# A change to a kernel

A Trainium2 kernel in raw Bass. Each change is traced through the code before it is run; then its result is given, and at the end why.

## The inputs

From the reference program:

~~~python
D_MODEL = 1024
BATCH = 1
SEQ = 256
DEPTH = 2
D_MIX = 1024
M_HEADS = 4
M_HEAD_DIM = 96
M_WIDTH = M_HEADS * M_HEAD_DIM
M_CHUNK = 128
CONV_WIDTH = 4
A_HEADS = 6
A_NOPE = 64
A_ROPE = 32
A_QK_DIM = A_NOPE + A_ROPE
A_V_DIM = 64
A_WIDTH = A_HEADS * A_V_DIM
A_Q_RANK = 256
A_KV_RANK = 128
ROPE_THETA = 10000.0
Q_BLOCK = 128
C_GROUPS = 4
C_GROUP_DIM = 64
C_WIDTH = C_GROUPS * C_GROUP_DIM
C_CHUNK = 128
IN_SIZES = (M_WIDTH, M_WIDTH, M_WIDTH, M_WIDTH, M_HEADS, M_HEADS,
            A_Q_RANK, A_KV_RANK, A_ROPE, C_WIDTH, C_WIDTH)
D_IN = 4 * M_WIDTH + 2 * M_HEADS + A_Q_RANK + A_KV_RANK + A_ROPE + 2 * C_WIDTH
N_GROUPS = 4
EXPERTS_PER_GROUP = 8
N_EXPERTS = N_GROUPS * EXPERTS_PER_GROUP
TOP_K = 2
D_EXPERT = 256
MOE_BLOCK = 256
EPS = 1e-6
DEPTH_2 = 1
HEAD_DIM = 64
N_HEADS_MOBA = 8
N_HEADS_SB = 8
WIDTH_MOBA = N_HEADS_MOBA * HEAD_DIM
WIDTH_SB = N_HEADS_SB * HEAD_DIM
MOBA_BLOCK = 256
MOBA_TOPK = 3
MOBA_Q_CHUNK = 16
SB_Q_BLOCK = 128
REL_BUCKETS = 32
def setup_inputs(seed=0):
    out = dict(first_inputs(seed))
    for name, value in second_inputs(seed + 1).items():
        if name != "x":
            out[name + "_2"] = value
    return out
def setup_inputs(seed=0):
    import zlib
    import numpy as np
    out = dict(_drawn_inputs(seed))
    spreads = {}
    factors = {'m_conv_b': 3.403,
     'a_q_norm': 4.251,
     'a_q_head_norm': 4.554,
     'a_k_head_norm': 3.703,
     'c_v_norm': 8.0,
     'mix_out_norm': 3.014,
     'ffn_norm': 2.776,
     'b_group': 7.808,
     'b_expert': 4.423,
     'norm_w_2': 8.0,
     'merge_gate_b_2': 41.656,
     'q_norm_w_2': 8.0,
     'k_norm_w_2': 8.0,
     'rel_bias_2': 5.98}
    for name, (base, spread) in spreads.items():
        noise = np.random.default_rng([zlib.crc32(name.encode()), seed]).standard_normal(out[name].shape)
        drawn = base * np.exp(spread * noise) if base else spread * noise
        out[name] = jnp.asarray(drawn.astype(out[name].dtype))
    for name, factor in factors.items():
        out[name] = (out[name] * factor).astype(out[name].dtype)
    return out
~~~

## The kernel

This version passes the check below. Parts that the changes do not touch are left out, as marked.

~~~python
from contextlib import ExitStack
import concourse.bass as bass
import numpy as np
from concourse import mybir
F32 = mybir.dt.float32
BF16 = mybir.dt.bfloat16
I32 = mybir.dt.int32
ALU = mybir.AluOpType
ACT = mybir.ActivationFunctionType
AX = mybir.AxisListType
P = 128
SEQ = 256
NT = SEQ // P
D = 1024
KD = D // P
DEPTH = 2
EPS = 1e-6
NEG = -1e30
N_GROUPS, PER_GROUP = 4, 8
NE = N_GROUPS * PER_GROUP
# ... lines 21 to 30 stand in the diff
FFN_AT = 11
M_HEADS, M_DIM = 4, 96
# ... lines 33 to 42 left out
SLOT = 4096
RING = 6
# ... lines 45 to 56 left out
def step_tiles(h):
    def pieces(first, last):
        out = []
        while first < last:
            stop = min(last, (first // KD + 1) * KD)
            out.append((TILES[first // KD], first % KD, stop - first // KD * KD))
            first = stop
# ... lines 64 to 69 left out
def second_banks():
# ... lines 71 to 81 left out
    for h in range(S_HEADS + 1):
        if h < S_HEADS:
            uses += [(f"z{h}", 4 + h % 2), (f"sc{h}", 6 + h % 2)]
        front, behind = step_tiles(h)
# ... lines 86 to 133 left out
    def __init__(self, eng, sem, base=0):
        self.eng, self.sem, self.n = eng, sem, base
# ... lines 136 to 141 left out
def program(nc, io, out, mixer=True, second=True):
    with ExitStack() as ctx:
        def sb(name, shape, dt=F32):
            return ctx.enter_context(nc.sbuf_tensor(name, shape, dt))
        def sem(name):
            return ctx.enter_context(nc.semaphore(name))
        bank = [ctx.enter_context(nc.psum_tensor(f"bank{b}", [P, HALF], F32)) for b in range(8)]
        ring = [sb(f"ring{s}", [P, SLOT]) for s in range(RING)]
        x = sb("x", [P, NT, D])
        consts = sb("consts", [P, sum(w for _, w in CONST_WIDTHS)])
        const = {}
        at = 0
# ... lines 154 to 157 left out
        late = ctx.enter_context(nc.sbuf_tensor("arena", [P, ARENA], F32))
        def place(at, *shape):
            n = 1
            for w in shape:
                n *= w
            assert at + n <= ARENA, (at, shape)
            v = late[:, at:at + n]
            if len(shape) == 2:
                return v.rearrange("p (a b) -> p a b", b=shape[1])
# ... lines 167 to 180 stand in the diff
        overint = sb("overint", [1, DEPTH, CELLS_OVER + 1], I32)
        cos_sin = sb("cos_sin", [P, 2, NT, ROPE // 2])
        square = place(0, D)
        at = [D]
        def nxt(*shape):
# ... lines 186 to 189 left out
            return place(at[0] - n, *shape)
# ... lines 191 to 214 left out
        tables = nxt(2, 3 * PAIRS).rearrange("p a (n q) -> p a n q", n=3)
        rows_at = nxt(PAIRS).bitcast(I32)
# ... lines 217 to 219 left out
        store_at = nxt(PAIRS).bitcast(I32)
        store_work = nxt(2, PAIRS)
        x_rows = nxt(2, D)
        xg = nxt(2, KD, P)
        silu = nxt(2, DE)
        hidden = nxt(2, DE)
# ... lines 226 to 231 stand in the diff
        a_square = place(NT * (M_WIDTH + C_WIDTH), NT, A_WIDTH)
        at[0] = 2 * M_HEADS * (3 + SEQ)
# ... lines 234 to 236 left out
        v_square = place(decay_at, NT, C_WIDTH)
# ... lines 238 to 242 left out
        conv_rows = place(kv_at, 2 * M_WIDTH)
        cb_rows = place(kv_at + 2 * M_WIDTH, P)
        gain_rows = place(kv_at + 2 * M_WIDTH + P, P)
        head_gain_rows = place(kv_at + 2 * M_WIDTH + 2 * P, QK_DIM)
# ... lines 247 to 250 left out
        prob = place(square_at, 2, 3 * P)
        probT = place(square_at + 6 * P, 2, 3 * P)
# ... lines 253 to 271 left out
        rope_work = place(square_at, 4, NT * A_HEADS, ROPE // 2)
        conv_w = nxt(2 * M_HEADS, 5)
        cb = nxt(C_GROUPS)
        gainT = nxt(FFN_AT + KD)
# ... lines 276 to 288 left out
        head_sums = nxt(80)
        head_rstd = nxt(80)
# ... lines 291 to 296 stand in the diff
        s_qk = nxt(NT, 2 * S_WIDTH)
        s_o = place(at[0] - 2 * NT * S_WIDTH, 2, NT * S_WIDTH).rearrange("p a (t n) -> p a t n", t=NT)
# ... lines 299 to 302 left out
        s_gates = nxt(NT, 2 * D)
        s_square = place(gl_at, 2 * S_WIDTH)
        s_rel = place(gl_at + 2 * S_WIDTH, 33)
        s_relT = place(gl_at + 2 * S_WIDTH + 64, S_HEADS)
        s_f = place(gl_at + 2 * S_WIDTH + 128, 384)
# ... lines 308 to 310 left out
        past_neg, past_add = place(late_at, SEQ), place(late_at + SEQ, SEQ)
        buckets = place(late_at + 2 * SEQ, 384)
        s_log = nxt(2, 3 * P)
        s_probT = nxt(2, 3 * P)
        s_prob = spare[:, 0:6 * P].rearrange("p (a n) -> p a n", a=2)
# ... lines 316 to 319 left out
        at[0] = second_end
# ... lines 321 to 373 left out
        s_gate_ready = sem("s_gate_ready")
# ... lines 375 to 382 stand in the diff
            plan, totals = bank_plan(MIXER_BANKS, totals)
            plans.append(plan)
        plan2, _ = bank_plan(second_banks(), totals)
        unit2, used2 = {}, [0] * RING
        for i, name in enumerate(SECOND_UNITS):
            used2[i % RING] += 1
            unit2[name] = (i % RING, used2[i % RING])
# ... lines 390 to 393 left out
        def copied(eng, plan, *names):
            for name in names:
                b, n = plan[name]
                eng.wait_ge(drained[b], n)
# ... lines 398 to 401 left out
        def unit_view(s, w):
            return ring[s][:, 0:KD * w].rearrange("p (k n) -> p k n", n=w)
# ... lines 404 to 413 left out
        logits_done = sem("logits_done")
# ... lines 415 to 418 left out
        rows_landed = [sem(f"rows_landed{b}") for b in range(2)]
        LAYER_ROWS = 16 * (PAIRS // 2)
# ... lines 421 to 425 left out
        tables_made = sem("tables_made")
# ... lines 427 to 433 stand in the diff
        PAIR_SEMS = ("turn_done", "gathered", "xg_ready", "up_done", "silu_ready",
                     "hidden_ready", "turned_ready", "down_done", "y_ready", "vec")
        def pair_sems(tag):
            return {n: sem(f"{tag}_{n}") for n in PAIR_SEMS}
        main = pair_sems("main")
# ... lines 439 to 441 left out
        extra_rows = [sem(f"over{l}_rows_landed") for l in range(DEPTH)]
        extra_landed = [[sem(f"over{l}_landed{par}") for par in range(2)] for l in range(DEPTH)]
        extra_freed = [[sem(f"over{l}_freed{par}") for par in range(2)] for l in range(DEPTH)]
        UP_LO, UP_HI, DOWN = (2, 5), (3, 0), (4, 1)
        of_pair = [1, 1, 0, 0, 0, 1]
        over_land = [[extra_landed[l][par] for par in of_pair] for l in range(DEPTH)]
        over_wait = [[extra_freed[l][par] for par in of_pair] for l in range(DEPTH)]
# ... lines 449 to 462 stand in the diff
        y_store = nc.dram_tensor("y_store", [2 * SEQ + 1, D], F32, kind="Internal").ap()
        y_back = [xf[:, :, :, :].rearrange("p t k i -> p t (k i)"),
                  xfT[:, :, :].rearrange("p k s -> p (k s)").rearrange("p (t d) -> p t d", t=NT)]
# ... lines 466 to 468 left out
        def _(sp):
# ... lines 470 to 473 left out
            for half in range(2):
                c0, c1 = UNIT_COLS[2]
                sp.dma_start(unit_view(2, c1 - c0)[:, 4 * half:4 * half + 4, :],
                             io["w_in"][0, half * HALF:(half + 1) * HALF, c0:c1].rearrange("(k p) n -> p k n", p=P))\
# ... lines 478 to 499 stand in the diff
                small(conv_rows[0:4, :], io["m_conv_w"][l])
# ... lines 501 to 503 left out
                small(gain_rows[FFN_AT:FFN_AT + KD, :], io["ffn_norm"][l].rearrange("(k p) -> k p", p=P))
# ... lines 505 to 523 left out
            for l in range(DEPTH):
                if mixer:
                    for s in UNIT_ORDER:
# ... lines 527 to 534 left out
                        sp.wait_ge(freed[s], l * layer_uses[s] + 1)
                        sp.dma_start(unit_view(s, c1 - c0),
                                     io["w_in"][l, :, c0:c1].rearrange("(k p) n -> p k n", p=P))\
                          .then_inc(landed[s], 16)
# ... lines 539 to 544 left out
                                 const["zeros"].unsqueeze(1).broadcast_to([P, 16, SEQ])).then_inc(y_zeroed, 16)
                    for s in range(2):
# ... lines 547 to 566 stand in the diff
                    for s in range(RING):
                        sp.wait_ge(freed[s], (l + 1) * layer_uses[s] + 1)
                    with sp.Fori(0, n_over) as j:
# ... lines 570 to 576 stand in the diff
            if second:
                def unit(name, src):
                    s, n = unit2[name]
                    sp.wait_ge(freed[s], DEPTH * layer_uses[s] + n)
                    k = src.shape[0] // P
                    sp.dma_start(ring[s][:, :].rearrange("p (k n) -> p k n", k=k),
                                 src.rearrange("(k p) n -> p k n", p=P)).then_inc(landed[s], 16)
# ... lines 584 to 586 left out
                for name in SECOND_UNITS[0:RING]:
# ... lines 588 to 601 left out
                sp.dma_start(xf[:, :, :, :].rearrange("p t k i -> p (t k i)"),
                             io["merge_gate_b_2"].broadcast_to([P, 2 * D])).then_inc(loaded_merge_bias, 16)
# ... lines 604 to 613 left out
            last = PER * DEPTH + (1 if second else 0)
            for t in range(NT):
                sp.wait_ge(x_tile_ready if t == 0 else x_ready, last)
# ... lines 617 to 619 left out
        def _(pool):
# ... lines 621 to 645 left out
            for l in range(DEPTH):
                m = PER * l
                if mixer:
# ... lines 649 to 676 left out
                    pool.tensor_tensor(w_router[:, :, :], w_router[:, :, :], gainT[:, FFN_AT:].unsqueeze(2)
                                       .broadcast_to([P, KD, N_GROUPS + NE]), ALU.mult).then_inc(router_ready, 1)
# ... lines 679 to 702 left out
                rstd_of(stats[:, 8:9], stats[:, 0:1], D, rstd_ready)
                pool.wait_ge(squares, 5 * l + 4)
                step(pool.tensor_scalar(stats[:, 1:2], stats[:, 1:2], 1.0 / D, EPS, ALU.mult, ALU.add))
# ... lines 706 to 708 left out
                step(pool.tensor_scalar(stats[:, 9:10], stats[:, 2:3], 1.0 / D, stats[:, 1:2], ALU.mult, ALU.add))
                power(stats[:, 9:10], rstd_ready)
                step(pool.memset(x_rows[:, 1, :], 0.0))
                def fetch(pair, at, land):
                    pool.indirect_dma_start(x_rows[:, pair % 2, :], None, x_store,
                                            bass.IndirectOffsetOnAxis(at[:, pair:pair + 1], 0),
                                            bounds_check=last_row, oob_is_err=False).then_inc(land, 16)
                def scatter(pair):
                    pool.indirect_dma_start(y_store, bass.IndirectOffsetOnAxis(store_at[:, pair:pair + 1], 0),
# ... lines 718 to 721 left out
                for pair in range(PAIRS):
                    if pair >= 2:
                        pool.wait_ge(main["gathered"], 2 * (l * PAIRS + pair - 1))
# ... lines 725 to 731 stand in the diff
                pool.wait_ge(over_ready, l + 1)
                n_over = pool.value_load(overint[0:1, l, CELLS_OVER:CELLS_OVER + 1], min_val=0, max_val=2)
                with pool.If(n_over > 0):
                    pool.wait_ge(main["gathered"], 2 * (l + 1) * PAIRS)
                    pool.wait_ge(extra_slots[l], OVER_PAIRS + 1)
                    for pair in range(OVER_PAIRS):
                        if pair >= 2:
                            pool.wait_ge(extra[l]["gathered"], 2 * (pair - 1))
                        fetch(pair, over_rows_at, extra_rows[l])
                        pool.wait_ge(extra_rows[l], 16 * (pair + 1))
# ... lines 742 to 748 left out
        def _(pe):
            def gather(half, buf, S, dst, release=None):
                for i in range(4):
                    k = 4 * half + i
                    ins = pe.transpose(dst[:, i * P:(i + 1) * P],
                                       x_rows[:, buf, :].rearrange("p (i k) -> p k i", k=KD)[:, k, :], ident)
                    if release is not None and i == 0:
                        ins.then_inc(release, 1)
                ins.then_inc(S["gathered"], 1)
            def add_rows(par, n, release=None, stop=False):
                for t in range(NT):
                    ins = pe.matmul(bank[2 * t + n][:, :], hot[:, par, t * P:(t + 1) * P],
                                    out_rows[:, par, n * HALF:(n + 1) * HALF], start=False, stop=stop,
                                    skip_group_check=True)
                    if release is not None and t == 0:
                        ins.then_inc(release, 1)
                return ins
            def close_banks(l):
                q = (l + 1) * PAIRS - 1
                for t in range(NT):
                    for n in range(2):
                        if t == 0:
                            pe.wait_ge(main["y_ready"], 2 * q + n + 3)
                        ins = pe.matmul(bank[2 * t + n][:, :], hot[:, 1, t * P:(t + 1) * P],
# ... lines 773 to 785 stand in the diff
                    for k in range(4):
                        for e in range(2):
                            at = CELL * e
# ... lines 789 to 809 stand in the diff
                                       hidden[:, par, :].rearrange("p (f c) -> p c f", c=2)[:, c, :], ident)
# ... lines 811 to 817 stand in the diff
                    for c in range(2):
                        for e in range(2):
                            ins = pe.matmul(bank[5 + n][CELL * e:CELL * (e + 1), :],
                                            turned[:, par, c, CELL * e:CELL * (e + 1)],
# ... lines 822 to 832 stand in the diff
                    pe.matmul(bank[b][:, :], zeros[:, 0:P], zeros, start=True, stop=False, skip_group_check=True)
            def add_zeros(n):
                for i in range(n):
                    pe.matmul(bank[i % 4][:, :], zeros[:, 0:P], zeros, start=False, stop=False, skip_group_check=True)
            for s in range(RING):
                pe.nop().then_inc(freed[s], 1)
# ... lines 839 to 857 left out
            def mix(l):
# ... lines 859 to 867 left out
                def lands(s, n):
                    pe.wait_ge(landed[s], l * layer_lands[s] + 16 * n)
                def token_unit(u, name, t, k0=0, k1=KD, release=None):
# ... lines 871 to 879 left out
                    for k in range(k0, k1):
                        ins = pe.matmul(dst[:, 0:w], xfT[:, k, t * P:(t + 1) * P], unit_view(u, w)[:, k, :],
                                        start=(k == 0), stop=(k == KD - 1))
                        if release is not None and k == 0:
                            ins.then_inc(freed[release], 1)
                    if k1 == KD:
                        done(ins, name)
                def head_unit(u, i, name, release=None):
                    dst = open_bank(name)
                    lands(u, 1)
                    for h in range(2):
                        for k in range(KD):
# ... lines 892 to 894 left out
                            if release is not None and h == 0 and k == 0:
                                ins.then_inc(freed[release], 1)
# ... lines 897 to 1039 left out
                rows = xf[:, :, :, :].rearrange("p t k i -> p t (k i)")
# ... lines 1041 to 1047 left out
                def project(t, n, ks, first=False, last=False):
# ... lines 1049 to 1052 left out
                    for k in ks:
# ... lines 1054 to 1056 left out
                        if first and t == 0 and n == 0 and k == ks[0]:
                            ins.then_inc(freed[5], 1)
                        if ks[0] == 3 and t == 1 and n == 1 and k == ks[0]:
                            ins.then_inc(freed[0], 1)
# ... lines 1061 to 1129 left out
                def turn_raw(t, half):
                    copied(pe, plan, f"out{2 * t + half}")
                    for i in range(4):
                        at = (4 * half + i) * P
                        ins = pe.transpose(bank[2 * t + half][:, i * P:(i + 1) * P], x[:, t, at:at + P], ident)
                        if t == 1 and half == 0 and i == 0:
                            ins.then_inc(freed[1], 1)
                    ins.then_inc(xf_turned, 1)
                def router_logits(t):
# ... lines 1139 to 1144 left out
                    ins.then_inc(logits_done, 1)
# ... lines 1146 to 1156 left out
            for l in range(DEPTH):
# ... lines 1158 to 1167 left out
                def by_slot(dst, hot, values, kinds):
                    for e in range(2):
                        for t in range(NT):
                            for i in range(2):
                                ins = pe.matmul(dst[CELL * e:CELL * (e + 1), 0:kinds * PAIRS], hot[:, t, i, 0:CELL],
# ... lines 1173 to 1179 left out
                q0 = l * PAIRS
                pe.wait_ge(exp_wanted, l + 1)
                pe.wait_ge(rows_landed[0], l * LAYER_ROWS + 16)
                for half in range(2):
                    gather(half, 0, main, bank[4 + 2 * half])
                pe.wait_ge(gates_ready, 2 * l + 1)
                for e in range(2):
                    for t in range(NT):
                        pe.matmul(bank[7][CELL * e:CELL * (e + 1), 2 * PAIRS:3 * PAIRS], lane_hot_bf[:, t, 0, :],
                                  pick[:, t, 0, :].rearrange("p (q e) -> p e q", e=2)[:, e, :],
# ... lines 1190 to 1211 stand in the diff
                    for par in range(2):
                        pe.nop().then_inc(extra_freed[l][par], 1)
# ... lines 1214 to 1221 left out
                    pe.wait_ge(extra_rows[l], 16)
                    for half in range(2):
# ... lines 1224 to 1232 stand in the diff
                    add_rows(1, 0, stop=True)
                    add_rows(1, 1, stop=True).then_inc(extra_sums[l], 1)
                with pe.Else():
                    pe.nop()
            def last_block():
# ... lines 1238 to 1244 left out
                def unit(name, cols):
                    s, n = unit2[name]
                    pe.wait_ge(landed[s], DEPTH * layer_lands[s] + 16 * n)
                    return ring[s][:, :].rearrange("p (k n) -> p k n", n=cols)
                behind = []
                def give_back(ins):
                    if behind:
                        ins.then_inc(freed[unit2[behind.pop()][0]], 1)
                def token_tile(u, t, first=False, k0=0, k1=KD):
                    dst = bank[plan[f"{u}{t}"][0]] if k0 else open_bank(f"{u}{t}")
                    w = ring[unit2[u][0]][:, :].rearrange("p (k n) -> p k n", n=HALF) if k0 else unit(u, HALF)
# ... lines 1256 to 1399 left out
        def _(act):
            step = Chain(act, act_step)
            def expert_pair(par, q, S, gone=None):
                act.wait_ge(S["up_done"], q + 1)
                act.activation(silu[:, par, :], bank[5][:, 0:DE], ACT.Silu, scale=tables[:, par, 2, 0:1])\
                   .then_inc(S["silu_ready"], 1)
                if gone is not None:
                    act.wait_ge(scattered[par], gone)
                for n in range(2):
                    act.wait_ge(S["down_done"], 2 * q + (n + 1))
                    act.activation(out_rows[:, par, n * HALF:(n + 1) * HALF], bank[5 + n][:, :], ACT.Copy)\
                       .then_inc(S["y_ready"], 1)
# ... lines 1412 to 1584 left out
            for l in range(DEPTH):
                if mixer:
                    norm_turn(l)
                    mix(l)
                act.wait_ge(exp_wanted, l + 1)
# ... lines 1590 to 1604 stand in the diff
                    S = extra[l]
                    act.wait_ge(extra_slots[l], OVER_PAIRS + 1)
                    with act.Fori(0, n_over) as j:
                        for par in range(2):
                            expert_pair(par, 2 * j + par, S)
                with act.Else():
                    act.nop()
            def last_block():
# ... lines 1613 to 1619 left out
                for a, u in enumerate(("qa", "ka")):
                    for t in range(NT):
                        copy_out(f"{u}{t}", s_qk[:, t, a * S_WIDTH:(a + 1) * S_WIDTH], whole, scale=rstd[t])
                for a, u in enumerate(("va", "vb")):
                    for t in range(NT):
                        copy_out(f"{u}{t}", s_v[:, a, t, :], whole, scale=rstd[t])
                for a, kind in enumerate("qk"):
# ... lines 1627 to 1679 left out
        def _(dve):
            step = Chain(dve, vec_step)
            PAIR_LINKS, HOT_LINKS = 1, 2
            LAYER_LINKS = SCATTERED * PAIR_LINKS + (PAIRS - SCATTERED) * HOT_LINKS
# ... lines 1684 to 1689 left out
            def expert_pair(par, q, S, links, more=True, by_hot=False):
                link = Chain(dve, S["vec"], links)
                now, after = tables[:, par, :, :], tables[:, 1 - par, :, :]
                if by_hot:
                    link.note(dve.tensor_scalar(hot[:, par, :], tokens, now[:, 0, 0:1], None, ALU.is_equal))
                link(dve.tensor_copy(after[:, :, 0:PAIRS - 1], now[:, :, 1:PAIRS]))
                dve.wait_ge(S["silu_ready"], q + 1)
                dve.scalar_tensor_tensor(hidden[:, par, :], silu[:, par, :], tables[:, par, 1, 0:1],
                                         bank[5][:, DE:2 * DE], ALU.mult, ALU.mult)\
                   .then_inc(S["hidden_ready"], 1)
                dve.wait_ge(S["turn_done"], q + 1)
                dve.tensor_copy(turned[:, par, :, :], bank[7][:, 0:2 * P].rearrange("p (c s) -> p c s", c=2))\
                   .then_inc(S["turned_ready"], 1)
                if par == 0 or more:
                    gain_half(0, q + 1, S, bank[4], 1 - par)
                    gain_half(1, q + 1, S, bank[4 if by_hot else 3], 1 - par)
            def choose(l, t):
# ... lines 1707 to 1710 left out
                dve.wait_ge(logits_done, 2 * l + t + 1)
# ... lines 1712 to 1793 left out
            def overflow(l):
                count = position[:, NT, :]
                cells, ahead, total = over[:, 0, :], over[:, 1, :], over[:, 2, :]
# ... lines 1797 to 1811 left out
                last = total[:, NE - 1:NE]
# ... lines 1813 to 1857 left out
            def mix(l):
                plan = plans[l]
                hd = slice(0, M_DIM)
                rows = xf[:, :, :, :].rearrange("p t k i -> p t (k i)")
# ... lines 1862 to 1988 left out
                rows = xf[:, :, :, :].rearrange("p t k i -> p t (k i)")
# ... lines 1990 to 2038 left out
                def denominator(t, src):
                    last = src[:, :, M_DIM:].rearrange("p h o -> p (h o)")
# ... lines 2041 to 2086 left out
                dve.tensor_copy(counts_bf[:, 0, :], const["before"])
# ... lines 2088 to 2107 left out
            dve.nop().then_inc(main["y_ready"], 2)
# ... lines 2109 to 2111 left out
            for l in range(DEPTH):
# ... lines 2113 to 2118 left out
                q0 = l * PAIRS
                finish_route(l)
                for half in range(2):
                    gain_half(half, q0, main, bank[4 + 2 * half], 0)
                dve.wait_ge(tables_made, 2 * l + 2)
                step(dve.tensor_copy(tables[:, 0, 1:3, :], bank[7][:, 0:2 * PAIRS].rearrange("p (n q) -> p n q", n=2)))
                dve.nop().then_inc(gates_ready, 1)
                step(dve.scalar_tensor_tensor(store_work[:, 0, :], bank[7][:, 2 * PAIRS:3 * PAIRS], -float(SEQ),
# ... lines 2127 to 2141 stand in the diff
                                more=(pair < PAIRS - 1), by_hot=(pair >= SCATTERED))
                dve.wait_ge(read_back, 32 * (l + 1))
# ... lines 2144 to 2147 left out
                with dve.If(n_over > 0):
                    S = extra[l]
# ... lines 2150 to 2157 left out
                    for pair in range(OVER_PAIRS):
                        if pair:
                            dve.wait_ge(extra_sums[l], pair)
                        link(dve.tensor_scalar(lane_over, slot_of, -float(CELL * NE + P * pair), None, ALU.add))
# ... lines 2162 to 2190 left out
            def last_block():
                plan = plan2
                rows = xf[:, :, :, :].rearrange("p t k i -> p t (k i)")
# ... lines 2194 to 2345 left out
    io = {name: nc.dram_tensor(f"in_{name}", a.shape, mybir.dt.from_np(a.dtype), kind="ExternalInput").ap()
          for name, a in arrays.items()}
# ... lines 2348 to 2352 left out
~~~

## The check

Each version is built for the chip and then run in the instruction-level simulator with its race detector on. The run must end, and the outputs must be finite and agree with the reference within bounds. A version can fail by a data race, a semaphore race, a deadlock, NaN or inf, wrong values, a read of memory that it has not written, or a refusal by the build. The simulator fills memory that was never written with NaN and refuses most reads of bytes that still belong to an earlier tile.

## Change 1, to the kernel above

~~~diff
--- before.py
+++ after.py
@@ -21,10 +21,12 @@
 DE = 256
 CELL = 64
 PAIRS = NE // 2
-ARENA = 19340
+ARENA = 20364
+MIXER_END = ARENA - 1024
 CELLS_OVER = 8
 FIRST_CONSTS = P + 1
 SCATTERED = PAIRS - 3
+LOOPED = 5
 TURN_BANKS = ((4, 5), (6, 7))
 OVER_PAIRS = CELLS_OVER // 2 + 1
 NO_TOKEN = 256.0
@@ -167,14 +169,15 @@
             if len(shape) == 3:
                 return v.rearrange("p (a b c) -> p a b c", b=shape[1], c=shape[2])
             return v
-        spare = sb("spare", [P, D])
+        spare = place(MIXER_END, D)
         gain_cols = sb("gain_cols", [P, DEPTH + 1, KD])
         rstd_row = spare[:, 6 * P:6 * P + SEQ]
         w_router = sb("w_router", [P, KD, N_GROUPS + NE])
         router_bias = sb("router_bias", [P, N_GROUPS + NE])
-        xf = sb("xf", [P, NT, KD, P])
+        xfs = sb("xfs", [P, 2 * NT * D])
+        xf = xfs[:, 0:NT * D].rearrange("p (t k i) -> p t k i", t=NT, k=KD)
         rawT = xf[:, :, :, :].rearrange("p t k i -> p (t k i)").rearrange("p (k s) -> p k s", k=KD)
-        xfT = sb("xfT", [P, KD, SEQ])
+        xfT = xfs[:, NT * D:].rearrange("p (k s) -> p k s", k=KD)
         stats = sb("stats", [P, 16])
         row_gain_in = sb("row_gain", [P, KD])[:, :]
         positions = sb("positions", [P, NT], I32)
@@ -226,6 +229,7 @@
         turned = nxt(2, 2, P)
         out_rows = nxt(2, D)
         biased = nxt(NT, NE)
+        once_at = at[0]
         conv_raw = place(0, 2 * M_HEADS, 3 + SEQ)
         m_square = place(0, NT, M_WIDTH)
         c_square = place(NT * M_WIDTH, NT, C_WIDTH)
@@ -291,6 +295,7 @@
         soft = nxt(A_HEADS, 2, NT)
         soft_square = nxt(A_HEADS, NT)
         second_end = at[0]
+        assert second_end <= MIXER_END and once_at + 2 * SLOT <= ARENA
         at[0] = 0
         s_v = nxt(2, NT * S_WIDTH).rearrange("p a (t n) -> p a t n", t=NT)
         s_z = nxt(2, NT * S_WIDTH).rearrange("p a (t n) -> p a t n", t=NT)
@@ -375,8 +380,12 @@
         s_o_ready = sem("s_o_ready")
         s_gates_in = sem("s_gates_in")
         s_rows = sem("s_rows")
+        ONCE = (RING, RING + 1, RING + 2)
+        homes = [r[:, :] for r in ring] + [place(once_at, SLOT), place(once_at + SLOT, SLOT), xfs[:, :]]
         landed = [sem(f"landed{s}") for s in range(RING)]
-        freed = [sem(f"freed{s}") for s in range(RING)]
+        landed_once = [sem("landed_once_up"), sem("landed_once_down")]
+        landed += [landed_once[0], landed_once[0], landed_once[1]]
+        freed = [sem(f"freed{s}") for s in range(RING)] + [None] * len(ONCE)
         PER = 2 if mixer else 1
         plans, totals = [], [0] * 8
         for _ in range(DEPTH):
@@ -427,7 +436,6 @@
         rows_known = sem("rows_known")
         stored = sem("stored")
         y_zeroed = sem("y_zeroed")
-        store_known = sem("store_known")
         scattered = [sem(f"scattered{par}") for par in range(2)]
         SCATTERS = [(SCATTERED + 1 - par) // 2 for par in range(2)]
         read_back = sem("read_back")
@@ -449,14 +457,16 @@
         over_free = [{s: extra_freed[l][of_pair[s]] if s in DOWN else None for s in range(RING)}
                      for l in range(DEPTH)]
         OVER_BYTES = 160
-        mixer_uses = [2 if s < 2 else 1 for s in range(RING)] if mixer else [0] * RING
-        layer_uses = [b + PAIRS // 2 for b in mixer_uses]
-        pair_bytes = [32 if s in DOWN else 64 for s in range(RING)]
-        layer_lands = [16 * b + PAIRS // 2 * n for b, n in zip(mixer_uses, pair_bytes)]
+        SETS = tuple(zip(UP_LO, UP_HI, DOWN))
+        mixer_uses = [2 if s < 2 else 1 for s in range(RING)] + [0] * len(ONCE)
+        pair_uses = [PAIRS // 2 if s in SETS[0] else 1 if s in ONCE else PAIRS // 2 - 1 for s in range(RING + len(ONCE))]
+        layer_uses = [b + n for b, n in zip(mixer_uses, pair_uses)]
+        pair_bytes = [128 if s in ONCE[0:2] else 32 if s in DOWN or s == ONCE[2] else 64 for s in range(RING + len(ONCE))]
+        layer_lands = [16 * b + u * n for b, u, n in zip(mixer_uses, pair_uses, pair_bytes)]
         def up_view(s):
-            return ring[s][:, :].rearrange("p (e w k f) -> p e w k f", e=2, w=2, k=KD // 2)
+            return homes[s].rearrange("p (e w k f) -> p e w k f", e=2, w=2, k=KD // 2)
         def down_view(s):
-            return ring[s][:, :].rearrange("p (e c n) -> p e c n", e=2, c=2)
+            return homes[s].rearrange("p (e c n) -> p e c n", e=2, c=2)
         if second:
             skew = nc.dram_tensor("skew", [P, S_HEADS, 384], F32, kind="Internal").ap()
         x_store = nc.dram_tensor("x_store", [SEQ, D], F32, kind="Internal").ap()
@@ -478,22 +488,24 @@
                   .then_inc(loaded_half if half == 0 else landed[2], 16)
                 if half == 0:
                     sp.dma_start(x[:, 1, :], io["x"][0, P:2 * P, :]).then_inc(loaded_x[1], 16)
-            def load_pair(l, par, experts, lands, frees, used, first_rows=None):
-                for h, s in ((0, UP_LO[par]), (1, UP_HI[par])):
-                    if h == 1 and par == 1 and first_rows is not None:
-                        sp.wait_ge(rows_landed[0], first_rows)
+            def load_up(l, half, s, experts, lands, frees, used):
+                if frees[s] is not None:
                     sp.wait_ge(frees[s], used(s))
-                    for w, name in ((0, "w1"), (1, "w3")):
-                        for i, e in enumerate(experts):
-                            src = io[name][l, bass.ds(e, 1)].rearrange(
-                                "o (p k) f -> p (o k f)", p=P)[:, h * 1024:(h + 1) * 1024]
-                            sp.dma_start(up_view(s)[:, i, w].rearrange("p k f -> p (k f)"), src)\
-                              .then_inc(lands[s], 16)
-                s = DOWN[par]
-                sp.wait_ge(frees[s], used(s))
+                for w, name in ((0, "w1"), (1, "w3")):
+                    for i, e in enumerate(experts):
+                        src = io[name][l, bass.ds(e, 1)].rearrange(
+                            "o (p k) f -> p (o k f)", p=P)[:, half * 1024:(half + 1) * 1024]
+                        sp.dma_start(up_view(s)[:, i, w].rearrange("p k f -> p (k f)"), src).then_inc(lands[s], 16)
+            def load_down(l, s, experts, lands, frees, used):
+                if frees[s] is not None:
+                    sp.wait_ge(frees[s], used(s))
                 for i, e in enumerate(experts):
                     src = io["w2"][l, bass.ds(e, 1)].rearrange("o (p c) n -> p (o c n)", p=P)
                     sp.dma_start(down_view(s)[:, i].rearrange("p c n -> p (c n)"), src).then_inc(lands[s], 16)
+            def load_pair(l, slots, experts, lands, frees, used):
+                for half in range(2):
+                    load_up(l, half, slots[half], experts, lands, frees, used)
+                load_down(l, slots[2], experts, lands, frees, used)
             def mixer_loads(l):
                 def small(dst, src):
                     sp.dma_start(dst, src).then_inc(loaded_mixer, 16)
@@ -547,20 +559,30 @@
                         sp.wait_ge(freed[s], l * layer_uses[s] + 2)
                         sp.dma_start(unit_view(s, HALF), io["w_out"][l, :, s * HALF:(s + 1) * HALF].rearrange(
                             "(k p) n -> p k n", p=P)).then_inc(landed[s], 16)
-                last = PAIRS // 2 - 1
-                with sp.Fori(0, last) as j:
-                    for par in range(2):
-                        load_pair(l, par, [4 * j + 2 * par, 4 * j + (2 * par + 1)], landed, freed,
-                                  lambda s: j + (l * layer_uses[s] + mixer_uses[s] + 1), l * LAYER_ROWS + 16)
-                for par in range(2):
-                    if par:
+                def use(n):
+                    return lambda s: n + (l * layer_uses[s] + mixer_uses[s] + 1)
+                first, second_pair, third = [[2 * pair, 2 * pair + 1] for pair in range(3)]
+                load_pair(l, SETS[0], first, landed, freed, use(0))
+                load_up(l, 0, SETS[1][0], second_pair, landed, freed, use(0))
+                copied(sp, plans[l], "yTa0", "yTa1")
+                for half in range(2):
+                    load_up(l, half, ONCE[half], third, landed, freed, use(0))
+                sp.wait_ge(rows_landed[0], l * LAYER_ROWS + 16)
+                load_up(l, 1, SETS[1][1], second_pair, landed, freed, use(0))
+                load_down(l, SETS[1][2], second_pair, landed, freed, use(0))
+                sp.wait_ge(logits_done, 2 * l + 2)
+                load_down(l, ONCE[2], third, landed, freed, use(0))
+                with sp.Fori(0, LOOPED) as j:
+                    for n in range(2):
+                        load_pair(l, SETS[n], [4 * j + (6 + 2 * n), 4 * j + (7 + 2 * n)], landed, freed, use(j + 1))
+                for pair in range(PAIRS - 3, PAIRS):
+                    if pair == PAIRS - 1:
                         for a in range(2):
                             sp.wait_ge(scattered[a], 16 * SCATTERS[a] * (l + 1))
                         for choice in range(2):
                             sp.dma_start(y_back[choice], y_store[choice * SEQ:(choice + 1) * SEQ, :]
                                          .rearrange("(t p) d -> p t d", p=P)).then_inc(read_back, 16)
-                    load_pair(l, par, [4 * last + 2 * par, 4 * last + 2 * par + 1], landed, freed,
-                              lambda s: last + l * layer_uses[s] + mixer_uses[s] + 1)
+                    load_pair(l, SETS[1 - pair % 2], [2 * pair, 2 * pair + 1], landed, freed, use((pair - 1 + pair % 2) // 2))
                 sp.wait_ge(over_ready, l + 1)
                 n_over = sp.value_load(overint[0:1, l, CELLS_OVER:CELLS_OVER + 1], min_val=0, max_val=2)
                 with sp.If(n_over > 0):
@@ -570,7 +592,7 @@
                         for par in range(2):
                             experts = [sp.value_load(overint[0:1, l, bass.ds(4 * j + (2 * par + i), 1)],
                                                      min_val=0, max_val=NE - 1) for i in range(2)]
-                            load_pair(l, par, experts, over_land[l], over_wait[l], lambda s: j + 1)
+                            load_pair(l, SETS[par], experts, over_land[l], over_wait[l], lambda s: j + 1)
                     sp.wait_ge(extra_sums[l], OVER_PAIRS + 1)
                 with sp.Else():
                     sp.nop()
@@ -725,7 +747,7 @@
                     fetch(pair, rows_at, rows_landed[pair % 2])
                     if pair == 3:
                         pool.wait_ge(y_zeroed, 16 * (l + 1))
-                        pool.wait_ge(store_known, l + 1)
+                        pool.wait_ge(main["hidden_ready"], l * PAIRS + 1)
                     if pair >= 3:
                         pool.wait_ge(main["y_ready"], 2 * (l * PAIRS + pair - 3) + 4)
                         scatter(pair - 3)
@@ -773,13 +795,14 @@
                                         out_rows[:, 1, n * HALF:(n + 1) * HALF],
                                         start=False, stop=True, skip_group_check=True)
                         if t == 0 and n == 0:
-                            ins.then_inc(freed[DOWN[1]], 1)
+                            ins.then_inc(freed[SETS[0][2]], 1)
                         else:
                             ins.then_inc(acc_done, 2 if t == 0 else 1)
-            def expert_pair(par, q, S, land, free, lands, fetched, rows, more=True, add=False, open_acc=False):
+            def expert_pair(par, q, S, slots, land, free, lands, fetched, rows, more=True, add=False, open_acc=False,
+                            behind=None, own=False):
                 ahead = par == 0 or more
                 pe.wait_ge(S["y_ready"], 2 * q + 1)
-                for h, s in ((0, UP_LO[par]), (1, UP_HI[par])):
+                for h, s in enumerate(slots[0:2]):
                     pe.wait_ge(land[s], lands(s))
                     pe.wait_ge(S["xg_ready"], 2 * q + (h + 1))
                     view = up_view(s)
@@ -789,21 +812,21 @@
                             ins = pe.matmul(bank[5][CELL * e:CELL * (e + 1), :], xg[:, par, 4 * h + k, at:at + CELL],
                                             view[:, e, :, k, :],
                                             start=(h == 0 and k == 0), stop=(h == 1 and k == 3))
-                            if par == 1 and h == 0 and k == 0 and e == 0:
-                                ins.then_inc(free[DOWN[0]], 1)
-                            if h == 1 and k == 0 and e == 0 and free[UP_LO[par]] is not None:
-                                ins.then_inc(free[UP_LO[par]], 1)
+                            if behind is not None and h == 0 and k == 0 and e == 0:
+                                ins.then_inc(free[behind], 1)
+                            if h == 1 and k == 0 and e == 0 and free[slots[0]] is not None:
+                                ins.then_inc(free[slots[0]], 1)
                 ins.then_inc(S["up_done"], 1)
                 if open_acc:
                     zero_acc()
                 if ahead:
                     pe.wait_ge(rows[1 - par], fetched)
-                    gather(0, 1 - par, S, bank[4], free[UP_HI[par]])
-                    if par == 0 and not add:
+                    gather(0, 1 - par, S, bank[4], free[slots[1]])
+                    if not (own or add or open_acc):
                         gather(1, 1 - par, S, bank[3])
                 pe.wait_ge(S["y_ready"], 2 * q + 2)
                 if add:
-                    add_rows(1 - par, 0, None if ahead else free[UP_HI[par]])
+                    add_rows(1 - par, 0, None if ahead else free[slots[1]])
                 pe.wait_ge(S["hidden_ready"], q + 1)
                 for c in range(2):
                     ins = pe.transpose(bank[7][:, c * P:(c + 1) * P],
@@ -811,7 +834,7 @@
                 ins.then_inc(S["turn_done"], 1)
                 if add:
                     add_rows(1 - par, 1)
-                s = DOWN[par]
+                s = slots[2]
                 pe.wait_ge(land[s], lands(s))
                 pe.wait_ge(S["turned_ready"], q + 1)
                 for n in range(2):
@@ -822,11 +845,10 @@
                                             down_view(s)[:, e, c, n * HALF:(n + 1) * HALF],
                                             start=(c == 0), stop=(c == 1))
                     ins.then_inc(S["down_done"], 1)
-                if ahead and (par == 1 or add):
-                    own = add or open_acc
-                    if own:
+                if ahead and (own or add or open_acc):
+                    if add or open_acc:
                         pe.wait_ge(S["xg_ready"], 2 * q + 3)
-                    gather(1, 1 - par, S, bank[4 if own else 3], free[s] if par == 1 else None)
+                    gather(1, 1 - par, S, bank[4 if add or open_acc else 3], free[s] if own else None)
             zeros = const["zeros"].bitcast(BF16)
             def zero_acc():
                 for b in range(4):
@@ -1190,22 +1212,26 @@
                                   start=(t == 0), stop=(t == NT - 1))
                 by_slot(bank[7], lane_hot,
                         lambda t, i, e: gate_of[:, t, i, :, :].rearrange("p n (q e) -> p e n q", e=2)[:, e, :, :], 2)
-                last = PAIRS // 2 - 2
-                def land_count(j):
-                    return lambda s: j * pair_bytes[s] + (l * layer_lands[s] + 16 * mixer_uses[s] + pair_bytes[s])
-                def fetch_count(j, par):
-                    return 16 * j + (l * LAYER_ROWS + 16 * (1 + par))
-                with pe.Fori(0, last) as j:
-                    for par in range(2):
-                        expert_pair(par, 2 * j + (q0 + par), main, landed, freed, land_count(j), fetch_count(j, par),
-                                    rows_landed)
-                for pair in range(2 * last, PAIRS):
+                def land_count(u):
+                    return lambda s: u * pair_bytes[s] + (l * layer_lands[s] + 16 * mixer_uses[s] + pair_bytes[s])
+                def fetch_count(pair):
+                    return 16 * (pair // 2) + (l * LAYER_ROWS + 16 * (1 + pair % 2))
+                for pair, slots, behind in ((0, SETS[0], None), (1, SETS[1], SETS[0][2]), (2, ONCE, SETS[1][2])):
+                    expert_pair(pair % 2, q0 + pair, main, slots, landed, freed, land_count(0), fetch_count(pair),
+                                rows_landed, behind=behind)
+                with pe.Fori(0, LOOPED) as j:
+                    expert_pair(1, 2 * j + (q0 + 3), main, SETS[0], landed, freed, land_count(j + 1),
+                                16 * j + fetch_count(3), rows_landed)
+                    expert_pair(0, 2 * j + (q0 + 4), main, SETS[1], landed, freed, land_count(j + 1),
+                                16 * j + fetch_count(4), rows_landed, behind=SETS[0][2], own=True)
+                for pair in range(PAIRS - 3, PAIRS):
                     if pair == PAIRS - 1:
                         pe.wait_ge(over_ready, l + 1)
                         n_over = pe.value_load(overint[0:1, l, CELLS_OVER:CELLS_OVER + 1], min_val=0, max_val=2)
-                    expert_pair(pair % 2, q0 + pair, main, landed, freed, land_count(pair // 2),
-                                fetch_count(pair // 2, pair % 2), rows_landed, more=(pair < PAIRS - 1),
-                                add=(pair > SCATTERED), open_acc=(pair == SCATTERED))
+                    expert_pair(pair % 2, q0 + pair, main, SETS[1 - pair % 2], landed, freed, land_count((pair - 1 + pair % 2) // 2),
+                                fetch_count(pair), rows_landed, more=(pair < PAIRS - 1),
+                                add=(pair > SCATTERED), open_acc=(pair == SCATTERED),
+                                behind=SETS[pair % 2][2] if pair > SCATTERED else None)
                 close_banks(l)
                 with pe.If(n_over > 0):
                     S = extra[l]
@@ -1224,9 +1250,10 @@
                         gather(half, 0, S, bank[4 + 2 * half])
                     with pe.Fori(0, n_over) as j:
                         for par in range(2):
-                            expert_pair(par, 2 * j + par, S, over_land[l], over_free[l],
+                            expert_pair(par, 2 * j + par, S, SETS[par], over_land[l], over_free[l],
                                         lambda s: j * OVER_BYTES + OVER_BYTES,
-                                        32 * j + (32 + 16 * par), (extra_rows[l], extra_rows[l]), add=True)
+                                        32 * j + (32 + 16 * par), (extra_rows[l], extra_rows[l]), add=True,
+                                        behind=SETS[0][2] if par else None, own=(par == 1))
                     pe.wait_ge(S["y_ready"], n_over * 4 + 2)
                     pe.wait_ge(S["xg_ready"], n_over * 4 + 2)
                     pe.wait_ge(extra_rows[l], 16 * OVER_PAIRS)
@@ -1590,15 +1617,15 @@
                 act.activation(expout[:, :, 0:7], expin[:, :, 0:7], ACT.Exp).then_inc(exp_done, 1)
                 q0 = l * PAIRS
                 act.wait_ge(gates_ready, 2 * l + 2)
-                for par in range(2):
-                    expert_pair(par, q0 + par, main)
-                with act.Fori(0, PAIRS // 2 - 3) as j:
-                    for par in range(2):
-                        expert_pair(par, 2 * j + (q0 + par + 2), main, 16 * j + 16 * (SCATTERS[par] * l + 1))
-                for pair in range(PAIRS - 4, PAIRS):
-                    par = pair % 2
-                    expert_pair(par, q0 + pair, main,
-                                16 * (SCATTERS[par] * l + pair // 2) if pair < PAIRS - 1 else None)
+                def gone(pair):
+                    return 16 * (SCATTERS[pair % 2] * l + pair // 2)
+                for pair in range(3):
+                    expert_pair(pair % 2, q0 + pair, main, gone(pair) if pair == 2 else None)
+                with act.Fori(0, LOOPED) as j:
+                    for pair in (3, 4):
+                        expert_pair(pair % 2, 2 * j + (q0 + pair), main, 16 * j + gone(pair))
+                for pair in range(PAIRS - 3, PAIRS):
+                    expert_pair(pair % 2, q0 + pair, main, gone(pair) if pair < PAIRS - 1 else None)
                 act.wait_ge(over_ready, l + 1)
                 n_over = act.value_load(overint[0:1, l, CELLS_OVER:CELLS_OVER + 1], min_val=0, max_val=2)
                 with act.If(n_over > 0):
@@ -2127,15 +2154,16 @@
                                               tables[:, 0, 0, :], ALU.mult, ALU.add))
                 step(dve.tensor_scalar(store_work[:, 1, :], store_work[:, 0, :], SEQ - 0.5, const["spill"],
                                        ALU.is_gt, ALU.mult))
-                dve.scalar_tensor_tensor(store_at, store_work[:, 0, :], float(SEQ), store_work[:, 1, :],
-                                         ALU.add, ALU.add).then_inc(store_known, 1)
-                last = PAIRS // 2 - 2
-                with dve.Fori(0, last) as j:
-                    for par in range(2):
-                        expert_pair(par, 2 * j + (q0 + par), main,
-                                    2 * PAIR_LINKS * j + (l * LAYER_LINKS + par * PAIR_LINKS))
+                step(dve.scalar_tensor_tensor(store_at, store_work[:, 0, :], float(SEQ), store_work[:, 1, :],
+                                              ALU.add, ALU.add))
+                for pair in range(3):
+                    expert_pair(pair % 2, q0 + pair, main, l * LAYER_LINKS + pair * PAIR_LINKS)
+                with dve.Fori(0, LOOPED) as j:
+                    for pair in (3, 4):
+                        expert_pair(pair % 2, 2 * j + (q0 + pair), main,
+                                    2 * PAIR_LINKS * j + (l * LAYER_LINKS + pair * PAIR_LINKS))
                 over_rows_of = overflow(l)
-                for pair in range(2 * last, PAIRS):
+                for pair in range(PAIRS - 3, PAIRS):
                     expert_pair(pair % 2, q0 + pair, main,
                                 l * LAYER_LINKS + pair * PAIR_LINKS
                                 + max(pair - SCATTERED, 0) * (HOT_LINKS - PAIR_LINKS),
~~~

### Trace

1. Hunks in order.
 - Constants: `ARENA` goes from 19340 to 20364 floats, with `MIXER_END` = 19340 and `LOOPED` = 5.
 - `spare` moves into the arena; `xf` and `xfT` become views of `xfs`.
 - `once_at` and an assert are added.
 - `homes`, `landed_once` and `freed` gain three one-shot slots, 6 to 8. `store_known` is removed.
 - `SETS`, use counts and byte counts change.
 - SP loads are split into `load_up` and `load_down`, with a new schedule.
 - Pool waits on `hidden_ready`.
 - PE: `expert_pair` takes `slots`, `behind`, `own`; the loop starts at pair 3; `close_banks` frees slot 4.
 - ACT and DVE loops are re-cut, and `overflow` moves to just before pair 13.

2. Space. `spare` leaves as 1024 floats and the arena grows by 1024. `xfs` is 2·2·1024 = 4096, equal to `xf` 2048 plus `xfT` 2048. The total is unchanged. `homes[8]` has 4096 columns, which matches both `up_view` (2·2·4·256) and `down_view` (2·2·1024). `place` is defined before `spare` uses it.

3. Slots: `UP_LO, UP_HI, DOWN = (2, 5), (3, 0), (4, 1)` gives SETS[0] = (2,3,4) and SETS[1] = (5,0,1). Set 0 serves pairs 0, 3, 5, 7, 9, 11, 13, 15, which is 8 uses. Set 1 serves 1, 4, 6, 8, 10, 12, 14, which is 7. `pair_uses` says 8 and 7.
 SP loop at j=0: experts 6,7 (pair 3, set 0) and 8,9 (pair 4, set 1), both `use(1)`. At j=4: experts 22,23 (pair 11) and 24,25 (pair 12), `use(5)`. Tail: `(pair - 1 + pair % 2) // 2` is 6, 6, 7 for pairs 13, 14, 15, on sets 0, 1, 0. PE uses the same indices in `land_count`. The counts agree.

4. Does each use of a ring slot give exactly one `freed`? The first up slot is freed at h == 1 in every pair. The second is freed by `gather(0, ..., free[slots[1]])`, and for pair 15 by `add_rows`.
 Down slots:
 - Pair 0's slot 4 by pair 1's `behind`; pair 1's slot 1 by pair 2's `behind`.
 - Pairs 3, 5, ..., 11 (slot 4) by the following even pair's `behind=SETS[0][2]`.
 - Pairs 4, 6, ..., 12 (slot 1) by `own=True` in the last gather.
 - Pair 13's slot 4 by pair 14; pair 14's slot 1 by pair 15; pair 15's slot 4 by `close_banks`.
 Pair 13 has `behind` None and `own` False, and pair 12 has already freed slot 1. None is missing or double, so the later `(l + 1) * layer_uses[s] + 1` is met exactly.

5. One-shot landings. The two up halves share `landed_once[0]`: eight DMAs of 16 make 128, and `pair_bytes` is 128 for both. PE waits for 128 in layer 0 and 256 in layer 1, always the full total. This matters because the Trainium skill's DMA page says an intermediate value does not tell which bytes landed. Down is 2·16 = 32. Their `freed` is None, and both the loads and `expert_pair` tolerate None.

6. Fetch counts. Pair 0 waits `rows_landed[1]` ≥ 16; pair 1 waits `rows_landed[0]` ≥ 32. Pair 3 waits 48 on row buffer 0, where pair 4 is the third fetch. Pair 4 waits 48 on buffer 1 for pair 5. Pair 14 waits 128 for pair 15, the eighth. Pool's fetch of pair 4 needs `gathered` ≥ 6 (pairs 0 to 2) and pair 0's `y_ready`; neither depends on pair 4. No cycle appears.

7. Banks. Odd pairs in the loop now gather the second half early into bank 3. Could DVE still be reading bank 3 for the current pair? PE has already waited `xg_ready` at 2q+2, which covers both halves of that pair, before this gather. DVE reads `bank[4 if by_hot else 3]`: bank 4 from pair 13, and PE uses bank 4 when `add or open_acc`, also from pair 13. Pair 12 uses bank 3 on both sides. `zero_acc` at pair 13 follows the same `xg_ready` wait.

8. ACT and DVE loops. `gone(2)` is 16·1 for pair 0's scatter; `gone(3)` is 16 on parity 1; `gone(4)` is 32. `gone(13)` is 16·6 (pairs 1 to 11), and `gone(14)` is 16·7 (pairs 0 to 12 even). In the loop, link bases are `l * LAYER_LINKS + pair` plus 2j. `overflow` still precedes pair 13 on DVE, while PE waits `over_ready` only at pair 15.

9. Is `store_at` written before Pool's scatter without `store_known`? It is now inside `step(...)`. The instruction is emitted as the argument, so the call can only attach the increment and wait afterwards; the Chain body is left out, but it carries a count and its engine. DVE then issues pair 0's multiply, whose `hidden_ready` reaches `l * PAIRS + 1`. Pool waits for that before scatter 0. If the Chain waits as its name and use suggest, this is ordered.

10. Overflow loop: SETS[par] agrees with `of_pair`. Par 1 frees slot 4 through `behind` and slot 1 through `own`; par 0 frees neither in its last gather. This equals the old releases.

11. `xfs` as pair 2's down weights. SP waits `logits_done` ≥ 2l+2. Projections and router products are PE work issued before the second increment, and the Trainium skill states that matmuls complete in program order. Later, `y_back` overwrites `xfs` only after all 13 scatters, and scatter 2 depends on pair 2's `down_done` through `y_ready`. Both edges close.

12. Arena slots 6 and 7 overwrite mixer storage from `once_at`. SP waits `copied(sp, plans[l], "yTa0", "yTa1")`. Is attention last? `if ks[0] == 3 and t == 1 and n == 1` frees slot 0, the w_out half, after the group starting at k = 3, while the `first` group frees slot 5. Widths 384/384/256 fit attention being k 3 to 5, so yTa is the last part turned. The FFN buffers end at `once_at`, so they do not overlap.
 Late readers, such as statistics formed from `soft_square` or Pool's `gainT[:, FFN_AT:]` read, have their ordering in omitted lines. So does any one-time fill above `once_at`. No printed line shows a conflict.

13. `spare` in the arena: `second_end <= MIXER_END` keeps the mixer clear of it. The second block fitted the old 19340, so its unchanged sizes do not reach `spare` unless an omitted address is derived from `ARENA`. Slot 7 may overlap it during the experts, between `rstd_row`'s use in one norm and the next.

14. Could SP block the mixer by waiting for yTa? Pair 0 and slot 5 wait on `freed` from mixer PE work, and the w_out halves are issued earlier. The printed order has no later SP load that yTa needs. The `rows_landed` wait kept its place before slot 0's load.

15. Weighing: all counts, frees, banks and indices close. The riskiest new access is the early DMA into arena slots 6 and 7. The yTa wait covers it as far as the printed lines show, with late arena readers the remaining risk, as a data race. The forecast is a pass.

Verdict before the run: it passes the check (chance of passing: 69 in 100).

### Result

The version passed the check.

## Why change 1 passed

A near version deadlocked:

~~~text
DeadlockException: Deadlock detected!
simulate(): machine quiescent with 24 timeline(s) still parked — deadlock:
  core 0 I-1028: parked on SemWait { wait: SyncWait { sync_type: semaphore, id: 187, ant_name: Some("squares"), wait_mode: sem_ge_imm, wait_value: Some(6), wait_reg: None }, receive_overhead_ns: 35 }
  core 0 I-2152: parked on SemWait { wait: SyncWait { sync_type: semaphore, id: 174, ant_name: Some("landed5"), wait_mode: sem_ge_imm, wait_value: Some(528), wait_reg: None }, receive_overhead_ns: 12 }
[cut]
~~~

From that version to this one:

~~~diff
--- before.py
+++ after.py
@@ -583,5 +583,5 @@
                             sp.dma_start(y_back[choice], y_store[choice * SEQ:(choice + 1) * SEQ, :]
                                          .rearrange("(t p) d -> p t d", p=P)).then_inc(read_back, 16)
-                    load_pair(l, SETS[1 - pair % 2], [2 * pair, 2 * pair + 1], landed, freed, use(pair // 2))
+                    load_pair(l, SETS[1 - pair % 2], [2 * pair, 2 * pair + 1], landed, freed, use((pair - 1 + pair % 2) // 2))
                 sp.wait_ge(over_ready, l + 1)
                 n_over = sp.value_load(overint[0:1, l, CELLS_OVER:CELLS_OVER + 1], min_val=0, max_val=2)
@@ -1229,5 +1229,5 @@
                         pe.wait_ge(over_ready, l + 1)
                         n_over = pe.value_load(overint[0:1, l, CELLS_OVER:CELLS_OVER + 1], min_val=0, max_val=2)
-                    expert_pair(pair % 2, q0 + pair, main, SETS[1 - pair % 2], landed, freed, land_count(pair // 2),
+                    expert_pair(pair % 2, q0 + pair, main, SETS[1 - pair % 2], landed, freed, land_count((pair - 1 + pair % 2) // 2),
                                 fetch_count(pair), rows_landed, more=(pair < PAIRS - 1),
                                 add=(pair > SCATTERED), open_acc=(pair == SCATTERED),
~~~

The riskiest bookkeeping is the use index in the tail, after pair 2 went to the one-shot slots. `SETS[0]` now serves 8 pairs and `SETS[1]` 7. The ordinals of `SETS[1]` no longer follow `pair // 2` (those of `SETS[0]` still do), and `(pair - 1 + pair % 2) // 2` gives 6, 6, 7 for pairs 13, 14, 15.

The near version used `pair // 2`: 6, 7, 7. Only pair 14 is wrong. It is the seventh use of slots 5, 0 and 1, and index 7 asks for an eighth. PE's `land_count(7)` for slot 5 in layer 0 is 16 + 7·64 + 64 = 528, exactly the value in "landed5". Even with pair 14 loaded, slot 5 reaches only 16 + 7·64 = 464.

SP cannot load it either. `use(7)` wants `freed[5]` ≥ 9, while start (1), mixer (1) and pairs 1, 4, 6, 8, 10, 12 (6) give 8. The ninth increment comes from pair 14 itself. The SP park is in the cut part, so it is derived from the code. The "squares" wait for 6 is likely layer 1 waiting downstream.

The rule comes from the code, and the message confirms it: both sides must count a slot's own uses. With index 6, SP needs 8 and PE needs 464, and both are reachable.

On a chip. No chip run of this version is shown, and a pass in the simulator leaves that open.

The trace in hindsight. The forecast was right. Step 3 decided it by recounting uses per set and the tail indices 6, 6, 7; step 4 supplied the matching releases.

Step 4 is false in "freed at h == 1 in every pair": pair 2 uses `ONCE`, whose `freed` is None, so 15 of 16 pairs free a first up slot. Step 12 is false in "frees slot 0, the w_out half, after the group starting at k = 3": the increment sits on that group's first matmul for t = 1, n = 1 (`k == ks[0]`). Step 1 is false in naming `landed_once` among the lists that gain three slots: it holds two semaphores, and `landed` is the list that gains three entries.

Steps 9, 11, 12 and 13 rested partly on left-out lines: the Chain body, other readers of `xfs`, late arena readers and addresses. The run settles these for the simulator on these inputs only.

To carry over. When a change moves some iterations of a slot rotation to other buffers, recount each slot's own uses and compare the last trips' wait values with the increments available, on the loader and on the consumer.
